# A change to a kernel

A Trainium2 kernel in Tile for eight cores. Each change is traced through the code before it is run; then its result is given, and at the end why.

## The inputs

From the reference program:

~~~python
D_MODEL = 1024
BATCH = 1
SEQ = 1024
DEPTH = 1
CHUNK = 64
Q_BLOCK = 128
SB_HEADS = 8
SB_HEAD_DIM = 64
SB_WIDTH = SB_HEADS * SB_HEAD_DIM
HG_HEADS = 4
HG_HEAD_DIM = 128
HG_WIDTH = HG_HEADS * HG_HEAD_DIM
N_BRANCH = 2
D_FF = 4 * D_MODEL
IN_COLS = 3 * SB_WIDTH + 4 * HG_WIDTH + N_BRANCH * D_MODEL
EPS = 1e-6
kernel_name = "hybrid_stickbreak_hgrn2_gated_merge"
_drawn_inputs = setup_float32
def setup_float32(seed: int = 0) -> dict:
    key = jax.random.key(0)
    ks = jax.random.split(key, 14)
    f32 = jnp.float32
    def nrm(k, shape, fan_in):
        return jax.random.normal(k, shape, f32) * (fan_in ** -0.5)
    return {
        "x": jax.random.normal(ks[0], (BATCH, SEQ, D_MODEL), f32),
        "norm1_g": 1.0 + 0.05 * jax.random.normal(ks[1], (DEPTH, D_MODEL), f32),
        "w_in": nrm(ks[2], (DEPTH, D_MODEL, IN_COLS), D_MODEL),
        "b_gate": 0.05 * jax.random.normal(ks[3], (DEPTH, N_BRANCH * D_MODEL), f32),
        "lb_logits": 0.5 * jax.random.normal(ks[4], (DEPTH + 1, HG_WIDTH), f32),
        "hg_norm_g": 1.0 + 0.05 * jax.random.normal(ks[5], (DEPTH, HG_WIDTH), f32),
        "w_o_sb": nrm(ks[6], (DEPTH, SB_WIDTH, D_MODEL), SB_WIDTH),
        "w_o_hg": nrm(ks[7], (DEPTH, HG_WIDTH, D_MODEL), HG_WIDTH),
        "w_out": nrm(ks[8], (DEPTH, D_MODEL, D_MODEL), D_MODEL),
        "norm2_g": 1.0 + 0.05 * jax.random.normal(ks[9], (DEPTH, D_MODEL), f32),
        "w_ff1": nrm(ks[10], (DEPTH, D_MODEL, D_FF), D_MODEL),
        "w_ff2": nrm(ks[11], (DEPTH, D_FF, D_MODEL), D_FF),
        "final_g": 1.0 + 0.05 * jax.random.normal(ks[12], (D_MODEL,), f32),
    }
def setup_float32(seed=0):
    import zlib
    import numpy as np
    out = dict(_drawn_inputs(seed))
    spreads = {}
    factors = {'b_gate': 6.422, 'lb_logits': 2.921, 'hg_norm_g': 3.533}
    for name, (base, spread) in spreads.items():
        noise = np.random.default_rng([zlib.crc32(name.encode()), seed]).standard_normal(out[name].shape)
        drawn = base * np.exp(spread * noise) if base else spread * noise
        out[name] = __import__('jax').numpy.asarray(drawn.astype(out[name].dtype))
    for name, factor in factors.items():
        out[name] = (out[name] * factor).astype(out[name].dtype)
    return out
def setup_inputs():
    return {k: jnp.asarray(v).astype(jnp.bfloat16) for k, v in setup_float32(0).items()}
~~~

## The kernel

This version passes the check below.

~~~python
from concourse import mybir
import concourse.bass as bass
from concourse.libnrt import get_dma_mask_from_physical, logical_to_physical_core_id
from concourse.replica_groups import CoreAddress
from concourse.masks import make_identity, make_upper_triangular, make_lower_triangular
BF = mybir.dt.bfloat16
F = mybir.dt.float32
AF = mybir.ActivationFunctionType
ALU = mybir.AluOpType
EPS = 1e-6
GROUPS = [list(range(8))]
NEG = -30000.0
CLAMP = 80.0
BIG = 1.0e30
def input_shard_spec():
    return {"x": (None, ("core_a", "core_b", "hbm"), None)}
def kernel(tc, ins, outs):
    nc = tc.nc
    out = outs[0]
    x = ins["x"]
    w_in = ins["w_in"][0]
    pid = nc.partition_id()
    half = pid % 2
    hp = (pid // 2) * 2
    hd = pid // 2
    def sync_dep(later, earlier):
        tc.add_manual_dep(later.ins, earlier.ins.name, mybir.DependencyInfo(mybir.DependencyClass.Sync, mybir.DependencyReason.DATA), reason="pace")
    def order_dep(later, earlier):
        tc.add_manual_dep(later.ins, earlier.ins.name, mybir.DependencyInfo(mybir.DependencyClass.NoSync, mybir.DependencyReason.DATA), reason="order")
    import contextlib
    es = contextlib.ExitStack()
    per = es.enter_context(tc.sbuf_pool(name="per", bufs=1))
    psum = es.enter_context(tc.psum_pool(name="psum", bufs=1))
    def mm_bank(dt=F, n=512):
        return psum.tile([128, n], dt, tag="mm", bufs=2, name="mmb")
    def z_bank():
        return psum.tile([128, 512], F, tag="z", bufs=4, name="zb")
    W1 = per.tile([128, 8, 4096], BF, tag="W1", name="W1")
    WOS = per.tile([128, 4, 1024], BF, tag="WOS", name="WOS")
    WOH = per.tile([128, 4, 1024], BF, tag="WOH", name="WOH")
    WOUT = per.tile([128, 8, 1024], BF, name="WOUT")
    ident = per.tile([128, 128], BF, name="ident")
    ones = per.tile([128, 128], BF, name="ones")
    prmT = per.tile([128, 32], F, name="prmT")
    xT = per.tile([128, 8, 128], BF, name="xT")
    gT_all = per.tile([128, 2, 8, 128], BF, name="gT_all")
    oR = per.tile([128, 2, 4, 128], BF, name="oR")
    epst = per.tile([128, 1], F, name="epst")
    ph1 = tc.sbuf_pool(name="ph1", bufs=1)
    p1 = ph1.__enter__()
    apool = tc.sbuf_pool(name="att", bufs=1)
    ap = apool.__enter__()
    earlyA = tc.sbuf_pool(name="earlyA", bufs=1, side="right")
    pa = earlyA.__enter__()
    earlyB = tc.sbuf_pool(name="earlyB", bufs=1, side="right")
    pe = earlyB.__enter__()
    xnT = pa.tile([128, 8, 8, 128], BF, name="xnT")
    orecv = per.tile([128, 2, 8, 128], BF, name="orecv")
    st_all = per.tile([128, 8, 128], BF, name="st_all")
    ccm = tc.collective(replica_groups=GROUPS, shared_outs=[xnT[:], gT_all[:], orecv[:], st_all[:]], sems=6)
    cc = ccm.__enter__()
    nc.scalar.preload_act_table_set("natural_log_exp_and_others")
    xo = pa.tile([128, 1024], BF, name="xo")
    nc.sync.dma_start(out=xo[:], in_=x[0])
    prm = pa.tile([16, 128], BF, name="prm")
    nc.scalar.dma_start(out=prm[0:8, :], in_=ins["norm1_g"][0].rearrange("(a b) -> a b", b=128))
    nc.scalar.dma_start(out=prm[8:16, :], in_=ins["norm2_g"][0].rearrange("(a b) -> a b", b=128))
    wv3 = w_in.rearrange("(c p) f -> p c f", p=128)
    whi = pa.tile([128, 8, 128], BF, name="whi")
    wh = [pe.tile([128, 8, 128], BF, name="wh%d" % n) for n in range(3)] + [whi]
    wsb = pa.tile([128, 8, 192], BF, name="wsb")
    wg = pa.tile([128, 8, 2, 128], BF, name="wg")
    def load_wh(n):
        off = (1536, 2560, 3072, 2048)[n]
        return nc.sync.dma_start(out=wh[n][:], in_=wv3[:, :, bass.ds(hd * 128 + off, 128)])
    def load_sb(n):
        return nc.sync.dma_start(out=wsb[:, :, n * 64:(n + 1) * 64], in_=wv3[:, :, bass.ds(pid * 64 + n * 512, 64)])
    load_sb(0)
    load_sb(1)
    load_wh(0)
    load_sb(2)
    make_identity(nc, ident[:])
    nc.vector.memset(ones[:], 1.0)
    nc.vector.memset(epst[:], EPS)
    pp = mm_bank(BF, 1024)
    nc.tensor.transpose(pp[:, 0:16], prm[:], ident[0:16, 0:16])
    nc.vector.tensor_copy(prmT[:, 0:16], pp[:, 0:16])
    g1T = prmT[:, 0:8]
    g2T = prmT[:, 8:16]
    xnm = pa.tile([128, 8, 128], BF, name="xnm")
    ss = p1.tile([128, 1], F, name="ss")
    nc.scalar.activation(xnm[:].rearrange("p c f -> p (c f)"), xo[:], AF.Square, accum_out=ss[:])
    rs = p1.tile([128, 1], F, name="rs")
    nc.scalar.activation(rs[:], ss[:], AF.Ln, scale=1.0 / 1024, bias=epst[:])
    nc.scalar.activation(rs[:], rs[:], AF.Exp, scale=-0.5)
    xn = pa.tile([128, 1024], BF, name="xn")
    nc.vector.tensor_scalar(xn[:], xo[:], rs[:], None, op0=ALU.mult)
    pt = mm_bank(BF, 1024)
    for c in range(8):
        nc.tensor.transpose(pt[:, c * 128:(c + 1) * 128], xn[:, c * 128:(c + 1) * 128], ident[:])
    for q in range(2):
        cs = slice(q * 4, q * 4 + 4)
        ev = nc.vector.tensor_tensor(xnm[:, cs, :], pt[:].rearrange("p (c f) -> p c f", f=128)[:, cs, :],
                                g1T[:, cs].unsqueeze(2).to_broadcast([128, 4, 128]), op=ALU.mult)
        inc = cc.remote_dma_broadcast_einops(xnT[:, cs, :, :], xnm[:, cs, :], remote_sem=cc.sems[q], repeat="R p c f -> S p c R f")
    loads = [load_wh(1), load_wh(2), load_wh(3)]
    sync_dep(loads[0], ev)
    for n in range(2):
        loads.append(nc.sync.dma_start(out=wg[:, :, n, :], in_=wv3[:, :, bass.ds(pid * 128 + 3584 + n * 1024, 128)]))
    prm2 = pa.tile([16, 128], BF, name="prm2")
    nc.vector.memset(prm2[:], 0.0)
    nc.gpsimd.dma_start(out=prm2[0:2, :], in_=ins["lb_logits"][:, bass.ds(hd * 128, 128)])
    nc.gpsimd.dma_start(out=prm2[2:4, :], in_=ins["b_gate"][0].rearrange("(a b) -> a b", b=1024)[:, bass.ds(pid * 128, 128)])
    nc.gpsimd.dma_start(out=prm2[4:5, :], in_=ins["hg_norm_g"][0:1, bass.ds(hd * 128, 128)])
    nc.gpsimd.dma_start(out=prm2[8:16, :], in_=ins["final_g"].rearrange("(a b) -> a b", b=128))
    pp = mm_bank(BF, 1024)
    nc.tensor.transpose(pp[:, 0:16], prm2[:], ident[0:16, 0:16])
    nc.vector.tensor_copy(prmT[:, 16:32], pp[:, 0:16])
    lbd = p1.tile([128, 1], F, name="lbd")
    nc.vector.tensor_tensor(lbd[:], prmT[:, 16:17], prmT[:, 17:18], op=ALU.subtract)
    for q in range(2):
        cc.wait_inc(cc.sems[q], inc, acquire=[xnT[:, q * 4:q * 4 + 4, :, :]])
    pt2 = mm_bank(BF, 1024)
    for c in range(8):
        nc.tensor.transpose(pt2[:, c * 128:(c + 1) * 128], xo[:, c * 128:(c + 1) * 128], ident[:])
    nc.scalar.copy(xT[:].rearrange("p c f -> p (c f)"), pt2[:])
    ut = p1.tile([128, 128], BF, name="ut")
    make_upper_triangular(nc, ut[:], val=1.0, diag=False)
    negtri = p1.tile([128, 128], BF, name="negtri")
    make_lower_triangular(nc, negtri[:], val=-1.0, diag=True)
    negm = p1.tile([128, 128], BF, name="negm")
    make_lower_triangular(nc, negm[:], val=NEG, diag=True)
    negones = p1.tile([128, 128], BF, name="negones")
    nc.vector.memset(negones[:], -1.0)
    mb = p1.tile([128, 128], BF, name="mb")
    nc.gpsimd.memset(mb[:], 1.0)
    mb3 = mb[:].rearrange("p (n w) -> p n w", w=8)
    nc.gpsimd.affine_select(out=mb3, in_=mb3, pattern=[[-8, 16], [0, 8]], compare_op=ALU.is_ge, fill=0.0, base=0, channel_multiplier=1)
    nc.gpsimd.affine_select(out=mb3, in_=mb3, pattern=[[8, 16], [1, 8]], compare_op=ALU.is_ge, fill=0.0, base=0, channel_multiplier=-1)
    m8 = p1.tile([128, 128], BF, name="m8")
    nc.gpsimd.memset(m8[:], 0.0)
    m83 = m8[:].rearrange("p (n w) -> p n w", w=16)
    nc.gpsimd.memset(m83[:, :, 8:16], 1.0)
    nc.gpsimd.affine_select(out=m83, in_=m83, pattern=[[-16, 8], [0, 16]], compare_op=ALU.is_ge, fill=0.0, base=0, channel_multiplier=1)
    nc.gpsimd.affine_select(out=m83, in_=m83, pattern=[[16, 8], [0, 16]], compare_op=ALU.is_ge, fill=0.0, base=7, channel_multiplier=-1)
    par = p1.tile([128, 8], F, name="par")
    nc.gpsimd.memset(par[:], 0.0)
    nc.gpsimd.memset(par[:].rearrange("p (a b) -> p a b", b=2)[:, :, 1:2], 1.0)
    flO = p1.tile([128, 1], F, name="flO")
    nc.vector.tensor_copy(flO[:], par[:, bass.ds(pid, 1)])
    flE = p1.tile([128, 1], F, name="flE")
    nc.vector.tensor_scalar(flE[:], flO[:], -1.0, 1.0, op0=ALU.mult, op1=ALU.add)
    def load(dst, src, depth=4):
        d = nc.sync.dma_start(out=dst, in_=src)
        sync_dep(d, loads[-depth])
        loads.append(d)
    def stream(dst, src, piece):
        n = dst.shape[1]
        for a in range(0, n, piece):
            load(dst[:, a:a + piece, :], src[a * 128:(a + piece) * 128, :].rearrange("(a p) f -> p a f", p=128))
    stream(WOS, ins["w_o_sb"][0], 1)
    stream(WOH, ins["w_o_hg"][0], 1)
    stream(WOUT, ins["w_out"][0], 1)
    for a in range(8):
        for hh in range(4):
            load(W1[:, a, hh * 1024:(hh + 1) * 1024], ins["w_ff1"][0, a * 128:(a + 1) * 128, hh * 1024:(hh + 1) * 1024])
    xnf = xnT[:].rearrange("p c a f -> p c (a f)")
    QT = p1.tile([128, 1024], BF, name="QT")
    KT = p1.tile([128, 1024], BF, name="KT")
    nc.vector.memset(KT[64:128, :], 0.0)
    def proj_qk(hh):
        b = mm_bank()
        for c in range(8):
            nc.tensor.matmul(b[:], lhsT=wsb[:, c, 0:128], rhs=xnf[:, c, hh * 512:(hh + 1) * 512], start=(c == 0), stop=(c == 7))
        nc.scalar.activation(QT[:, hh * 512:(hh + 1) * 512], b[:], AF.Copy, scale=0.125)
        nc.vector.tensor_copy(KT[0:64, hh * 512:(hh + 1) * 512], b[64:128, :])
    proj_qk(1)
    osend = p1.tile([128, 2, 8, 128], BF, name="osend")
    nc.vector.memset(osend[:, 0], 0.0)
    incs, exps, pres = [], [None], []
    Sz = [[p1.tile([128, 512], BF, name="Sx%d%d" % (g, j)) for j in range(2)] for g in range(2)]
    for g in range(2):
        for j in range(2):
            nc.vector.memset(Sz[g][j][:], 0.0)
    Ss = [Sz[0][0], Sz[1][0]]
    gsend = p1.tile([128, 2, 8, 128], BF, name="gsend")
    units = [(i, g) for i in range(7, -1, -1) for g in (1, 0) if i < 4 * (g + 1)]
    def pre():
        i, g = units[len(pres)]
        lo = max(0, i * 128 - g * 512)
        r = slice(lo, 512)
        qs = slice(g * 512 + lo, g * 512 + 512)
        z = z_bank()
        nc.tensor.matmul(z[:, r], lhsT=KT[:, i * 128:(i + 1) * 128], rhs=QT[:, qs], start=True, stop=True)
        e = ap.tile([128, 512], F, tag="ze", bufs=2, name="e")
        nc.scalar.activation(e[:, r], z[:, r], AF.Exp)
        exps[0] = nc.scalar.activation(e[:, r], e[:, r], AF.Ln, bias=1.0)
        sp = ap.tile([128, 512], BF, tag="sp", bufs=4, name="sp")
        nc.vector.scalar_tensor_tensor(sp[:, r], e[:, r], 80.0, z[:, r], op0=ALU.min, op1=ALU.max)
        if i * 128 >= g * 512:
            nc.vector.tensor_tensor(sp[:, lo:lo + 128], sp[:, lo:lo + 128], ut[:], op=ALU.mult)
        pres.append((z, sp))
    for _ in range(4):
        pre()
    xh = pe.tile([128, 8, 4, 128], BF, name="xh")
    for q in range(4):
        cs = slice(q * 2, q * 2 + 2)
        nc.vector.tensor_copy(xh[:, cs, :, :], xnT[:, cs, bass.ds(half * 4, 4), :])
    xhf = xh[:].rearrange("p c a f -> p c (a f)")
    lb = p1.tile([128, 1], F, name="lb")
    omlb = p1.tile([128, 1], F, name="omlb")
    romlb = p1.tile([128, 1], F, name="romlb")
    rlb = p1.tile([128, 1], F, name="rlb")
    for t_, r_, sc_ in ((lb, rlb, -1.0), (omlb, romlb, 1.0)):
        nc.scalar.activation(r_[:], lbd[:], AF.Exp, scale=sc_)
        nc.vector.tensor_scalar(r_[:], r_[:], 1.0, None, op0=ALU.add)
        nc.vector.reciprocal(t_[:], r_[:])
    def proj_h(n):
        b = mm_bank()
        for c in range(8):
            nc.tensor.matmul(b[:], lhsT=wh[n][:, c, :], rhs=xhf[:, c, :], start=(c == 0), stop=(c == 7))
        return b
    def expo(b, scale, name):
        t = pe.tile([128, 512], F, tag="sg", bufs=3, name=name)
        nc.scalar.activation(t[:], b[:], AF.Exp, scale=scale)
        return t
    pf = proj_h(0)
    sf = expo(pf, -1.0, "sf")
    nc.vector.tensor_scalar(sf[:], sf[:], 1.0, None, op0=ALU.add)
    nc.vector.reciprocal(sf[:], sf[:])
    lf = pe.tile([128, 512], F, name="lf")
    nc.scalar.activation(lf[:], sf[:], AF.Ln, scale=omlb[:], bias=lb[:])
    Bx = p1.tile([128, 513], F, name="Bx")
    nc.gpsimd.memset(Bx[:, 0:1], 0.0)
    nc.vector.tensor_tensor_scan(Bx[:, 1:513], ones[:, 0:1].to_broadcast([128, 512]), lf[:], 0.0, op0=ALU.mult, op1=ALU.add)
    B = Bx[:, 1:513]
    sk = expo(pf, 1.0, "sk")
    kT = p1.tile([128, 512], BF, name="kT")
    nc.vector.tensor_scalar(sk[:], sk[:], 1.0, romlb[:], op0=ALU.add, op1=ALU.mult)
    nc.vector.reciprocal(sk[:], sk[:])
    nc.vector.tensor_copy(kT[:], sk[:])
    pq = proj_h(1)
    sq_ = expo(pq, -1.0, "sq_")
    nc.vector.tensor_scalar(sq_[:], sq_[:], 1.0, None, op0=ALU.add)
    nc.vector.reciprocal(sq_[:], sq_[:])
    qT = p1.tile([128, 512], BF, name="qT")
    nc.vector.tensor_tensor(qT[:], pq[:], sq_[:], op=ALU.mult)
    vp = p1.tile([128, 8, 128], BF, name="vp")
    b = mm_bank()
    for tb in (7, 6, 5, 4, 3, 2, 1, 0):
        for c in range(8):
            nc.tensor.matmul(b[:, tb * 64:(tb + 1) * 64], lhsT=xnT[:, c, tb, :], rhs=wsb[:, c, 128:192], start=(tb == 7 and c == 0), stop=(c == 7), skip_group_check=True)
    b3 = b[:].rearrange("p (a f) -> p a f", f=64)
    nc.vector.tensor_scalar(vp[:, :, 0:64], b3, flE[:], None, op0=ALU.mult)
    nc.vector.tensor_scalar(vp[:, :, 64:128], b3, flO[:], None, op0=ALU.mult)
    proj_qk(0)
    iv = p1.tile([128, 4, 128], BF, name="iv")
    b = mm_bank()
    for tb in range(4):
        for c in range(8):
            last_proj = nc.tensor.matmul(b[:, tb * 128:(tb + 1) * 128], lhsT=xh[:, c, tb, :], rhs=whi[:, c, :], start=(tb == 0 and c == 0), stop=(c == 7), skip_group_check=True)
    nc.vector.tensor_copy(iv[:].rearrange("p a f -> p (a f)"), b[:])
    pg = proj_h(2)
    sg_ = expo(pg, -1.0, "sg_")
    nc.vector.tensor_scalar(sg_[:], sg_[:], 1.0, None, op0=ALU.add)
    nc.vector.reciprocal(sg_[:], sg_[:])
    ggT = p1.tile([128, 512], BF, name="ggT")
    nc.vector.scalar_tensor_tensor(ggT[:], pg[:], prmT[:, 20:21], sg_[:], op0=ALU.mult, op1=ALU.mult)
    earlyB.__exit__(None, None, None)
    wk = tc.sbuf_pool(name="wk", bufs=1, reuse_waits="tile")
    wp = wk.__enter__()
    def hgrn():
        sT = p1.tile([128, 4, 128], BF, name="sT")
        def expmul(args, src, name, clamp=None, scale=1.0):
            E = wp.tile([128, 512], BF, tag="E", bufs=3, name="E")
            nc.scalar.activation(E[:], args, AF.Exp, scale=scale)
            o = wp.tile([128, 512], BF, tag=name, name=name)
            nc.vector.tensor_tensor(o[:], E[:], src[:], op=ALU.mult)
            return o
        Bv = B.rearrange("p (n w) -> p n w", w=128)
        D = wp.tile([128, 512], F, tag="D", bufs=3, name="D")
        nc.gpsimd.tensor_tensor(D[:].rearrange("p (n w) -> p n w", w=128), Bv, Bv[:, :, 127:128].to_broadcast([128, 4, 128]), op=ALU.subtract)
        ki = expmul(D[:], kT, "ki", scale=-1.0)
        D = wp.tile([128, 512], F, tag="D", bufs=3, name="D")
        st = Bx[:, 0:512].rearrange("p (n w) -> p n w", w=128)[:, :, 0:1]
        nc.vector.tensor_tensor(D[:].rearrange("p (n w) -> p n w", w=128), Bv, st.to_broadcast([128, 4, 128]), op=ALU.subtract)
        qi = expmul(D[:], qT, "qi")
        qG = expmul(B, qT, "qG")
        dec = p1.tile([128, 4], F, name="dec")
        nc.scalar.activation(dec[:], D[:].rearrange("p (n w) -> p n w", w=128)[:, :, 127], AF.Exp)
        yield
        pk = mm_bank(BF, 1024)
        for c in range(4):
            nc.tensor.transpose(pk[:, c * 128:(c + 1) * 128], ki[:, c * 128:(c + 1) * 128], ident[:])
        kd = p1.tile([128, 512], BF, name="kd")
        nc.scalar.copy(kd[:], pk[:, 0:512])
        pkv = mm_bank()
        for c in range(4):
            nc.tensor.matmul(pkv[:, c * 128:(c + 1) * 128], lhsT=kd[:, c * 128:(c + 1) * 128], rhs=iv[:, c, :], start=(c == 0), stop=True, skip_group_check=True)
        S = p1.tile([128, 4, 128], F, name="S")
        Sb = p1.tile([128, 4, 128], BF, name="Sb")
        nc.vector.tensor_copy(S[:, 0, :], pkv[:, 0:128])
        for c in range(1, 4):
            nc.vector.scalar_tensor_tensor(S[:, c, :], S[:, c - 1, :], dec[:, c:c + 1], pkv[:, c * 128:(c + 1) * 128], op0=ALU.mult, op1=ALU.add)
        nc.vector.tensor_copy(Sb[:], S[:])
        inc = cc.remote_dma_broadcast_einops(st_all[:], Sb[:, 3, :], remote_sem=cc.sems[2], repeat="R p f -> S p R f")
        cc.wait_inc(cc.sems[2], inc, acquire=[st_all[:]])
        Sin = p1.tile([128, 128], BF, name="Sin")
        nc.vector.tensor_scalar(Sin[:], st_all[:, bass.ds(hp, 1), :].rearrange("p a f -> p (a f)"), flO[:], None, op0=ALU.mult)
        yield
        Xs = []
        for h in (64, 32, 16, 8):
            w = 2 * h
            n = 512 // w
            D = wp.tile([128, 512], F, tag="D", bufs=3, name="D")
            Bv = B.rearrange("p (n w) -> p n w", w=w)
            (nc.gpsimd if h in (32, 8) else nc.vector).tensor_tensor(D[:].rearrange("p (n w) -> p n w", w=w), Bv, Bv[:, :, h - 1:h].to_broadcast([128, n, w]), op=ALU.subtract)
            E = wp.tile([128, 512], BF, tag="E", bufs=3, name="E")
            Dv = D[:].rearrange("p (n w) -> p n w", w=w)
            Ew = E[:].rearrange("p (n w) -> p n w", w=w)
            nc.scalar.activation(Ew[:, :, 0:h], Dv[:, :, 0:h], AF.Exp, scale=-1.0)
            nc.scalar.activation(Ew[:, :, h:w], Dv[:, :, h:w], AF.Exp)
            X = wp.tile([128, 512], BF, tag="X%d" % h, name="X")
            Xv = X[:].rearrange("p (n w) -> p n w", w=w)
            Ev = E[:].rearrange("p (n w) -> p n w", w=w)
            nc.vector.tensor_tensor(Xv[:, :, 0:h], Ev[:, :, 0:h], kT[:].rearrange("p (n w) -> p n w", w=w)[:, :, 0:h], op=ALU.mult)
            nc.vector.tensor_tensor(Xv[:, :, h:w], Ev[:, :, h:w], qT[:].rearrange("p (n w) -> p n w", w=w)[:, :, h:w], op=ALU.mult)
            Xs.append(X)
            if h == 32:
                yield
        yield
        Bv = B.rearrange("p (n w) -> p n w", w=8)
        D = wp.tile([128, 512], F, tag="D", bufs=3, name="D")
        nc.vector.tensor_tensor(D[:].rearrange("p (n w) -> p n w", w=8), Bv, Bv[:, :, 3:4].to_broadcast([128, 64, 8]), op=ALU.subtract)
        nc.vector.tensor_scalar(D[:], D[:], CLAMP, -CLAMP, op0=ALU.min, op1=ALU.max)
        qb = expmul(D[:], qT, "qb")
        kb = expmul(D[:], kT, "kb", scale=-1.0)
        yield
        pb = mm_bank()
        for c in range(4):
            cs = slice(c * 128, (c + 1) * 128)
            nc.tensor.matmul(pb[:, cs], lhsT=kb[:, cs], rhs=qb[:, cs], start=(c == 0), stop=True, skip_group_check=True)
        t1 = wp.tile([128, 512], F, tag="D", bufs=3, name="t1")
        nc.vector.tensor_scalar(t1[:], pb[:], BIG, -BIG, op0=ALU.min, op1=ALU.max)
        t1b = wp.tile([128, 4, 128], BF, tag="E", bufs=3, name="t1b")
        nc.vector.tensor_tensor(t1b[:], t1[:].rearrange("p (c f) -> p c f", f=128), mb[:].unsqueeze(1).to_broadcast([128, 4, 128]), op=ALU.mult)
        p8 = mm_bank()
        for c in range(4):
            cs = slice(c * 128, (c + 1) * 128)
            nc.tensor.matmul(p8[:, cs], lhsT=Xs[3][:, cs], rhs=Xs[3][:, cs], start=(c == 0), stop=True, skip_group_check=True)
        t8 = wp.tile([128, 4, 128], BF, tag="E", bufs=3, name="t8")
        nc.vector.tensor_tensor(t8[:], p8[:].rearrange("p (c f) -> p c f", f=128), m8[:].unsqueeze(1).to_broadcast([128, 4, 128]), op=ALU.mult)
        nc.vector.tensor_tensor(sT[:], t1b[:], t8[:], op=ALU.add)
        yield
        for X, h in zip(Xs[:3], (64, 32, 16)):
            pl = mm_bank()
            for c in range(4):
                cs = slice(c * 128, (c + 1) * 128)
                nc.tensor.matmul(pl[:, cs], lhsT=X[:, cs], rhs=X[:, cs], start=(c == 0), stop=True, skip_group_check=True)
            plv = pl[:].rearrange("p (c f) -> p c f", f=128)
            for j in range(64 // h):
                s0 = j * 2 * h
                nc.vector.tensor_copy(sT[s0:s0 + h, :, s0 + h:s0 + 2 * h], plv[s0:s0 + h, :, s0 + h:s0 + 2 * h])
        yield
        po = mm_bank()
        for c in range(4):
            cs = slice(c * 128, (c + 1) * 128)
            nc.tensor.matmul(po[:, cs], lhsT=iv[:, c, :], rhs=sT[:, c, :], start=(c == 0), stop=False, skip_group_check=True)
            if c > 0:
                nc.tensor.matmul(po[:, cs], lhsT=Sb[:, c - 1, :], rhs=qi[:, cs], start=False, stop=False, skip_group_check=True)
        nc.tensor.matmul(po[:], lhsT=Sin[:], rhs=qG[:], start=False, stop=True, skip_group_check=True)
        osq = wp.tile([128, 512], BF, tag="E", bufs=3, name="osq")
        nc.scalar.activation(osq[:], po[:], AF.Square)
        pn = mm_bank()
        nc.tensor.matmul(pn[:], lhsT=ones[:], rhs=osq[:], start=True, stop=True)
        orr = wp.tile([128, 512], F, tag="D", bufs=3, name="orr")
        nc.scalar.activation(orr[:], pn[:], AF.Ln, scale=1.0 / 128, bias=epst[:])
        nc.scalar.activation(orr[:], orr[:], AF.Exp, scale=-0.5)
        og = wp.tile([128, 512], F, tag="D", bufs=3, name="og")
        nc.vector.tensor_tensor(og[:], orr[:], ggT[:], op=ALU.mult)
        nc.vector.tensor_tensor(osend[:, 0, bass.ds(half * 4, 4), :], po[:].rearrange("p (c f) -> p c f", f=128), og[:].rearrange("p (c f) -> p c f", f=128), op=ALU.mult)
        inc_o = cc.remote_dma_broadcast_einops(orecv[:, 0], osend[:, 0], remote_sem=cc.sems[4], rearrange="R p S f -> S p R f")
        incs.append(inc_o)
        yield
    oT = [None, psum.tile([128, 512], F, tag="oT1", name="oT")]
    def attn():
        for u, (i, g) in enumerate(units):
            z, sp = pres[u]
            if oT[g] is None:
                oT[g] = psum.tile([128, 512], F, tag="oT0", name="oT")
            lo = max(0, i * 128 - g * 512)
            diag = i * 128 >= g * 512
            r = slice(lo, 512)
            nc.tensor.matmul(z[:, r], lhsT=negtri[:], rhs=sp[:, r], start=False, stop=False, skip_group_check=True)
            first = i == 4 * g + 3
            if diag:
                nc.tensor.matmul(z[:, lo:lo + 128], lhsT=ident[:], rhs=negm[:], start=False, stop=first, skip_group_check=True)
            if not first:
                lo2 = lo + 128 if diag else 0
                nc.tensor.matmul(z[:, lo2:512], lhsT=negones[:], rhs=Ss[g][:, lo2:512], start=False, stop=True, skip_group_check=True)
            wt = ap.tile([128, 512], BF, tag="wt", bufs=2, name="wt")
            exps[0] = nc.scalar.activation(wt[:, r], z[:, r], AF.Exp)
            if i > 0:
                sn = Sz[g][1] if Ss[g] is Sz[g][0] else Sz[g][0]
                nc.vector.tensor_tensor(sn[:, r], Ss[g][:, r], sp[:, r], op=ALU.add)
                Ss[g] = sn
            nc.tensor.matmul(oT[g][:, r], lhsT=vp[:, i, :], rhs=wt[:, r], start=first, stop=(i == 0), skip_group_check=True)
            if len(pres) < len(units):
                pre()
            yield
    def gate(n, hh):
        b = psum.tile([128, 512], F, tag="oT0", name="gb")
        for c in range(8):
            m_ = nc.tensor.matmul(b[:], lhsT=wg[:, c, n, :], rhs=xnf[:, c, hh * 512:(hh + 1) * 512], start=(c == 0), stop=(c == 7))
            order_dep(m_, last_proj)
        nc.scalar.activation(gsend[:, n, hh * 4:hh * 4 + 4, :], b[:].rearrange("p (c f) -> p c f", f=128), AF.Identity, bias=prmT[:, 18 + n:19 + n])
    def gates():
        for n in range(2):
            for hh in range(2):
                gate(n, hh)
                if n == 1 and hh == 1:
                    incs.append(cc.remote_dma_broadcast_einops(gT_all[:], gsend[:], remote_sem=cc.sems[3], rearrange="R p n S f -> S p n R f"))
                yield
    gens = {"u": attn(), "h": hgrn(), "g": gates()}
    for step in "hugugughghuhuhuhuhu":
        next(gens[step])
    for gen in gens.values():
        for _ in gen:
            pass
    earlyA.__exit__(None, None, None)
    pw = es.enter_context(tc.sbuf_pool(name="pw", bufs=1, side="right", reuse_waits="tile"))
    W2a = pw.tile([128, 16, 1024], BF, name="W2a")
    stream(W2a, ins["w_ff2"][0][0:2048], 1)
    for g in range(2):
        nc.vector.tensor_copy(osend[:, 1, g * 4:g * 4 + 4, :], oT[g][:].rearrange("p (c f) -> p c f", f=128))
    inc_o = cc.remote_dma_broadcast_einops(orecv[:, 1], osend[:, 1], remote_sem=cc.sems[5], rearrange="R p S f -> S p R f")
    ov = orecv[:].rearrange("p n (a b) f -> p n a b f", b=2)
    cc.wait_inc(cc.sems[3], incs[0], acquire=[gT_all[:]])
    for n, sem in ((0, 4), (1, 5)):
        cc.wait_inc(cc.sems[sem], inc_o, acquire=[orecv[:, n]])
        nc.vector.tensor_tensor(oR[:, n], ov[:, n, :, 0, :], ov[:, n, :, 1, :], op=ALU.add)
    ccm.__exit__(None, None, None)
    wk.__exit__(None, None, None)
    apool.__exit__(None, None, None)
    ph1.__exit__(None, None, None)
    p2 = es.enter_context(tc.sbuf_pool(name="ph2", bufs=1))
    W2b = p2.tile([128, 16, 1024], BF, name="W2b")
    stream(W2b, ins["w_ff2"][0][2048:4096], 1)
    gS = gT_all
    for n in range(2):
        i_ = nc.scalar.activation(gS[:, n], gT_all[:, n], AF.Sigmoid)
        order_dep(i_, exps[0])
    order_dep(nc.scalar.preload_act_table_set("natural_log_exp_and_others"), i_)
    mT = p2.tile([128, 8, 128], BF, name="mT")
    def wo(W, n, jj, b):
        for j in range(4):
            for k in range(4):
                col = (jj * 4 + j) * 128
                nc.tensor.matmul(b[:, j * 128:(j + 1) * 128], lhsT=W[:, k, col:col + 128], rhs=oR[:, n, k, :], start=(j == 0 and k == 0), stop=(k == 3), skip_group_check=True)
        t = p2.tile([128, 512], BF, tag="mt%d" % n, bufs=2, name="t")
        nc.vector.tensor_tensor(t[:], b[:], gS[:, 1 - n, jj * 4:jj * 4 + 4, :].rearrange("p a f -> p (a f)"), op=ALU.mult)
        return t
    ts = [wo(WOH, 0, jj, z_bank()) for jj in range(2)]
    for jj in range(2):
        t = wo(WOS, 1, jj, z_bank())
        nc.vector.tensor_tensor(mT[:, jj * 4:jj * 4 + 4, :].rearrange("p a f -> p (a f)"), ts[jj][:], t[:], op=ALU.add)
    hT = p2.tile([128, 8, 128], F, name="hT")
    hg = p2.tile([128, 8, 128], BF, name="hg")
    for jj in range(2):
        b = mm_bank()
        for j in range(4):
            for k in range(8):
                col = (jj * 4 + j) * 128
                nc.tensor.matmul(b[:, j * 128:(j + 1) * 128], lhsT=WOUT[:, k, col:col + 128], rhs=mT[:, k, :], start=(j == 0 and k == 0), stop=(k == 7), skip_group_check=True)
        js = slice(jj * 4, jj * 4 + 4)
        nc.vector.tensor_tensor(hT[:, js, :], b[:].rearrange("p (c f) -> p c f", f=128), xT[:, js, :], op=ALU.add)
        nc.vector.tensor_tensor(hg[:, js, :], hT[:, js, :], g2T[:, js].unsqueeze(2).to_broadcast([128, 4, 128]), op=ALU.mult)
    sqh = orecv[:, 0]
    bst = mm_bank()
    for jj in range(2):
        js = slice(jj * 4, jj * 4 + 4)
        nc.scalar.activation(sqh[:, js, :], hT[:, js, :], AF.Square)
    for j in range(8):
        nc.tensor.matmul(bst[:, 0:128], lhsT=ones[:], rhs=sqh[:, j, :], start=(j == 0), stop=(j == 7))
    rb = p2.tile([128, 1, 128], F, name="rb")
    nc.scalar.activation(rb[:, 0, :], bst[:, 0:128], AF.Ln, scale=1.0 / 1024, bias=epst[:])
    nc.scalar.activation(rb[:], rb[:], AF.Exp, scale=-0.5)
    aT = p2.tile([128, 32, 128], BF, name="aT")
    for m4 in range(8):
        b = z_bank()
        for j in range(4):
            for k in range(8):
                col = (m4 * 4 + j) * 128
                nc.tensor.matmul(b[:, j * 128:(j + 1) * 128], lhsT=W1[:, k, col:col + 128], rhs=hg[:, k, :], start=(j == 0 and k == 0), stop=(k == 7), skip_group_check=True)
        r = p2.tile([128, 4, 128], F, tag="rl", bufs=2, name="r")
        nc.vector.scalar_tensor_tensor(r[:], b[:].rearrange("p (c f) -> p c f", f=128), 0.0, rb[:].to_broadcast([128, 4, 128]), op0=ALU.max, op1=ALU.mult)
        nc.scalar.activation(aT[:, m4 * 4:m4 * 4 + 4, :], r[:], AF.Square)
    fin = per.tile([64, 2, 8, 1024], BF, tag="W1", name="fin")
    ccm = tc.collective(replica_groups=GROUPS, shared_outs=[fin[:]], sems=2)
    cc = ccm.__enter__()
    cc.wait_entry_barrier(synchronizes=[fin[:]])
    def gather(hf):
        for arm in tc.SwitchCoreId([mybir.EngineType.Pool, mybir.EngineType.SP], n=128):
            r = arm.logical % 8
            base = arm.logical - r
            dst = logical_to_physical_core_id(base, 0)
            if r:
                peer = CoreAddress.from_physical(dst)
                cc.remote_dma(fin[:, hf, r, :], fin[:, hf, 0, :], remote_sem=cc.sems[hf], pid=peer.pnc, routing_id=peer.rid,
                              dma_engine_mask=get_dma_mask_from_physical(arm.pa.phys, dst))
            else:
                total = sum(bin(get_dma_mask_from_physical(logical_to_physical_core_id(base + k, 0), dst)).count("1") for k in range(1, 8))
                cc.wait_inc(cc.sems[hf], total, acquire=[fin[:, hf]])
                nc.sync.dma_start(out=out[0].rearrange("(r h p) f -> h p r f", h=2, p=64)[hf], in_=fin[:, hf])
    for hf in range(2):
        ts = slice(hf * 64, hf * 64 + 64)
        yT = p2.tile([128, 8, 64], F, tag="yT", bufs=2, name="yT")
        sqy = p2.tile([128, 8, 64], BF, tag="sqy", bufs=2, name="sqy")
        for jj in range(2):
            b = z_bank()
            for j in range(4):
                col = (jj * 4 + j) * 128
                for k in range(32):
                    nc.tensor.matmul(b[:, j * 64:(j + 1) * 64], lhsT=(W2a if k < 16 else W2b)[:, k % 16, col:col + 128], rhs=aT[:, k, ts], start=(j == 0 and k == 0), stop=(k == 31), skip_group_check=True)
            js = slice(jj * 4, jj * 4 + 4)
            nc.vector.tensor_tensor(yT[:, js, :], b[:, 0:256].rearrange("p (c f) -> p c f", f=64), hT[:, js, ts], op=ALU.add)
            nc.scalar.activation(sqy[:, js, :], yT[:, js, :], AF.Square)
        bs = mm_bank()
        for j in range(8):
            nc.tensor.matmul(bs[:, 0:64], lhsT=ones[:], rhs=sqy[:, j, :], start=(j == 0), stop=(j == 7))
        nc.vector.tensor_tensor(yT[:], yT[:], prmT[:, 24:32].unsqueeze(2).to_broadcast([128, 8, 64]), op=ALU.mult)
        ry = p2.tile([128, 1, 64], F, tag="ry", bufs=2, name="ry")
        nc.scalar.activation(ry[:, 0, :], bs[:, 0:64], AF.Ln, scale=1.0 / 1024, bias=epst[:])
        nc.scalar.activation(ry[:], ry[:], AF.Exp, scale=-0.5)
        yo = p2.tile([128, 8, 64], BF, tag="yo", bufs=1, name="yo")
        pt = mm_bank(BF, 1024)
        for jj in range(2):
            js = slice(jj * 4, jj * 4 + 4)
            nc.vector.tensor_tensor(yo[:, js, :], yT[:, js, :], ry[:].to_broadcast([128, 4, 64]), op=ALU.mult)
            for j in range(jj * 4, jj * 4 + 4):
                nc.tensor.transpose(pt[0:64, j * 128:(j + 1) * 128], yo[:, j, :], ident[:])
        nc.scalar.copy(fin[:, hf, 0, 0:512], pt[0:64, 0:512])
        nc.vector.tensor_copy(fin[:, hf, 0, 512:1024], pt[0:64, 512:1024])
        gather(hf)
    ccm.__exit__(None, None, None)
    es.close()
~~~

## The check

Each version is built for the chip and then run in the instruction-level simulator with its race detector on. The run must end, and the outputs must be finite and agree with the reference within bounds. A version can fail by a data race, a semaphore race, a deadlock, NaN or inf, wrong values, a read of memory that it has not written, or a refusal by the build. The simulator fills memory that was never written with NaN and refuses most reads of bytes that still belong to an earlier tile. Tile gives a tile its slot at its first write; tiles of one tag take their slots in the order in which the code first writes them, while other ready work may be reordered; a deadlock over slots is found when the kernel is built. The race detector takes semaphore waits and drains, with what follows from them, as order. Queue order serves between TensorE's matmuls and transposes, except in the row-tile case below; on another engine it does not order a compute instruction's write after an earlier compute instruction's read, whatever the distance. It also counts as data races, when nothing orders them, two engines on one PSUM bank and 32-partition quadrant, reads included; two matmuls from different row tiles of one tiling mode into one bank and quadrant; and two Pool instructions in which different Q7 cores both read or both write the same 16 partitions, the cores being counted from each operand's start partition. A wait on an engine's compute instruction covers its earlier compute instructions. Most reads of SBUF or PSUM bytes last written under another tensor's name are refused, padding included.

## Change 1, to the kernel above

~~~diff
--- before.py
+++ after.py
@@ -202,49 +202,6 @@
         pres.append((z, sp))
     for _ in range(4):
         pre()
-    xh = pe.tile([128, 8, 4, 128], BF, name="xh")
-    for q in range(4):
-        cs = slice(q * 2, q * 2 + 2)
-        nc.vector.tensor_copy(xh[:, cs, :, :], xnT[:, cs, bass.ds(half * 4, 4), :])
-    xhf = xh[:].rearrange("p c a f -> p c (a f)")
-    lb = p1.tile([128, 1], F, name="lb")
-    omlb = p1.tile([128, 1], F, name="omlb")
-    romlb = p1.tile([128, 1], F, name="romlb")
-    rlb = p1.tile([128, 1], F, name="rlb")
-    for t_, r_, sc_ in ((lb, rlb, -1.0), (omlb, romlb, 1.0)):
-        nc.scalar.activation(r_[:], lbd[:], AF.Exp, scale=sc_)
-        nc.vector.tensor_scalar(r_[:], r_[:], 1.0, None, op0=ALU.add)
-        nc.vector.reciprocal(t_[:], r_[:])
-    def proj_h(n):
-        b = mm_bank()
-        for c in range(8):
-            nc.tensor.matmul(b[:], lhsT=wh[n][:, c, :], rhs=xhf[:, c, :], start=(c == 0), stop=(c == 7))
-        return b
-    def expo(b, scale, name):
-        t = pe.tile([128, 512], F, tag="sg", bufs=3, name=name)
-        nc.scalar.activation(t[:], b[:], AF.Exp, scale=scale)
-        return t
-    pf = proj_h(0)
-    sf = expo(pf, -1.0, "sf")
-    nc.vector.tensor_scalar(sf[:], sf[:], 1.0, None, op0=ALU.add)
-    nc.vector.reciprocal(sf[:], sf[:])
-    lf = pe.tile([128, 512], F, name="lf")
-    nc.scalar.activation(lf[:], sf[:], AF.Ln, scale=omlb[:], bias=lb[:])
-    Bx = p1.tile([128, 513], F, name="Bx")
-    nc.gpsimd.memset(Bx[:, 0:1], 0.0)
-    nc.vector.tensor_tensor_scan(Bx[:, 1:513], ones[:, 0:1].to_broadcast([128, 512]), lf[:], 0.0, op0=ALU.mult, op1=ALU.add)
-    B = Bx[:, 1:513]
-    sk = expo(pf, 1.0, "sk")
-    kT = p1.tile([128, 512], BF, name="kT")
-    nc.vector.tensor_scalar(sk[:], sk[:], 1.0, romlb[:], op0=ALU.add, op1=ALU.mult)
-    nc.vector.reciprocal(sk[:], sk[:])
-    nc.vector.tensor_copy(kT[:], sk[:])
-    pq = proj_h(1)
-    sq_ = expo(pq, -1.0, "sq_")
-    nc.vector.tensor_scalar(sq_[:], sq_[:], 1.0, None, op0=ALU.add)
-    nc.vector.reciprocal(sq_[:], sq_[:])
-    qT = p1.tile([128, 512], BF, name="qT")
-    nc.vector.tensor_tensor(qT[:], pq[:], sq_[:], op=ALU.mult)
     vp = p1.tile([128, 8, 128], BF, name="vp")
     b = mm_bank()
     for tb in (7, 6, 5, 4, 3, 2, 1, 0):
@@ -253,23 +210,58 @@
     b3 = b[:].rearrange("p (a f) -> p a f", f=64)
     nc.vector.tensor_scalar(vp[:, :, 0:64], b3, flE[:], None, op0=ALU.mult)
     nc.vector.tensor_scalar(vp[:, :, 64:128], b3, flO[:], None, op0=ALU.mult)
-    proj_qk(0)
+    xh = pe.tile([128, 8, 4, 128], BF, name="xh")
+    for q in range(4):
+        cs = slice(q * 2, q * 2 + 2)
+        nc.vector.tensor_copy(xh[:, cs, :, :], xnT[:, cs, bass.ds(half * 4, 4), :])
+    xhf = xh[:].rearrange("p c a f -> p c (a f)")
+    lb = p1.tile([128, 1], F, name="lb")
+    omlb = p1.tile([128, 1], F, name="omlb")
+    for t_, sc_ in ((lb, -1.0), (omlb, 1.0)):
+        nc.scalar.activation(t_[:], lbd[:], AF.Exp, scale=sc_)
+        nc.vector.tensor_scalar(t_[:], t_[:], 1.0, None, op0=ALU.add)
+        nc.vector.reciprocal(t_[:], t_[:])
+    def proj_h(n):
+        b = mm_bank()
+        for c in range(8):
+            nc.tensor.matmul(b[:], lhsT=wh[n][:, c, :], rhs=xhf[:, c, :], start=(c == 0), stop=(c == 7))
+        xc = pe.tile([128, 512], F, tag="xc", bufs=2, name="xc")
+        nc.vector.tensor_scalar(xc[:], b[:], -CLAMP, None, op0=ALU.max)
+        en = pe.tile([128, 512], F, tag="en", bufs=1, name="en")
+        nc.scalar.activation(en[:], xc[:], AF.Exp, scale=-1.0)
+        sg = pe.tile([128, 512], F, tag="sg", bufs=2, name="sg")
+        nc.scalar.activation(sg[:], en[:], AF.Ln, bias=1.0)
+        nc.scalar.activation(sg[:], sg[:], AF.Exp, scale=-1.0)
+        return xc, en, sg
+    kT = p1.tile([128, 512], BF, name="kT")
+    qT = p1.tile([128, 512], BF, name="qT")
+    ggT = p1.tile([128, 512], BF, name="ggT")
+    Bx = p1.tile([128, 513], F, name="Bx")
+    nc.gpsimd.memset(Bx[:, 0:1], 0.0)
+    B = Bx[:, 1:513]
     iv = p1.tile([128, 4, 128], BF, name="iv")
-    b = mm_bank()
-    for tb in range(4):
-        for c in range(8):
-            last_proj = nc.tensor.matmul(b[:, tb * 128:(tb + 1) * 128], lhsT=xh[:, c, tb, :], rhs=whi[:, c, :], start=(tb == 0 and c == 0), stop=(c == 7), skip_group_check=True)
-    nc.vector.tensor_copy(iv[:].rearrange("p a f -> p (a f)"), b[:])
-    pg = proj_h(2)
-    sg_ = expo(pg, -1.0, "sg_")
-    nc.vector.tensor_scalar(sg_[:], sg_[:], 1.0, None, op0=ALU.add)
-    nc.vector.reciprocal(sg_[:], sg_[:])
-    ggT = p1.tile([128, 512], BF, name="ggT")
-    nc.vector.scalar_tensor_tensor(ggT[:], pg[:], prmT[:, 20:21], sg_[:], op0=ALU.mult, op1=ALU.mult)
-    earlyB.__exit__(None, None, None)
+    def hproj():
+        _, en, sg = proj_h(0)
+        nc.scalar.activation(B, sg[:], AF.Ln, scale=omlb[:], bias=lb[:])
+        nc.vector.scalar_tensor_tensor(kT[:], en[:], omlb[:], sg[:], op0=ALU.mult, op1=ALU.mult)
+        nc.vector.tensor_tensor_scan(Bx[:, 1:513], ones[:, 0:1].to_broadcast([128, 512]), B, 0.0, op0=ALU.mult, op1=ALU.add)
+        yield
+        xc, _, sg = proj_h(1)
+        nc.vector.tensor_tensor(qT[:], xc[:], sg[:], op=ALU.mult)
+        yield
+        b = mm_bank()
+        for tb in range(4):
+            for c in range(8):
+                nc.tensor.matmul(b[:, tb * 128:(tb + 1) * 128], lhsT=xh[:, c, tb, :], rhs=whi[:, c, :], start=(tb == 0 and c == 0), stop=(c == 7), skip_group_check=True)
+        nc.vector.tensor_copy(iv[:].rearrange("p a f -> p (a f)"), b[:])
+        yield
+        xc, _, sg = proj_h(2)
+        nc.vector.scalar_tensor_tensor(ggT[:], xc[:], prmT[:, 20:21], sg[:], op0=ALU.mult, op1=ALU.mult)
+        yield
     wk = tc.sbuf_pool(name="wk", bufs=1, reuse_waits="tile")
-    wp = wk.__enter__()
+    wps = []
     def hgrn():
+        wp = wps[0]
         sT = p1.tile([128, 4, 128], BF, name="sT")
         def expmul(args, src, name, clamp=None, scale=1.0):
             E = wp.tile([128, 512], BF, tag="E", bufs=3, name="E")
@@ -382,12 +374,10 @@
         inc_o = cc.remote_dma_broadcast_einops(orecv[:, 0], osend[:, 0], remote_sem=cc.sems[4], rearrange="R p S f -> S p R f")
         incs.append(inc_o)
         yield
-    oT = [None, psum.tile([128, 512], F, tag="oT1", name="oT")]
+    oT = [psum.tile([128, 512], F, tag="oT%d" % g, name="oT") for g in range(2)]
     def attn():
         for u, (i, g) in enumerate(units):
             z, sp = pres[u]
-            if oT[g] is None:
-                oT[g] = psum.tile([128, 512], F, tag="oT0", name="oT")
             lo = max(0, i * 128 - g * 512)
             diag = i * 128 >= g * 512
             r = slice(lo, 512)
@@ -409,10 +399,9 @@
                 pre()
             yield
     def gate(n, hh):
-        b = psum.tile([128, 512], F, tag="oT0", name="gb")
+        b = mm_bank()
         for c in range(8):
-            m_ = nc.tensor.matmul(b[:], lhsT=wg[:, c, n, :], rhs=xnf[:, c, hh * 512:(hh + 1) * 512], start=(c == 0), stop=(c == 7))
-            order_dep(m_, last_proj)
+            nc.tensor.matmul(b[:], lhsT=wg[:, c, n, :], rhs=xnf[:, c, hh * 512:(hh + 1) * 512], start=(c == 0), stop=(c == 7))
         nc.scalar.activation(gsend[:, n, hh * 4:hh * 4 + 4, :], b[:].rearrange("p (c f) -> p c f", f=128), AF.Identity, bias=prmT[:, 18 + n:19 + n])
     def gates():
         for n in range(2):
@@ -421,9 +410,15 @@
                 if n == 1 and hh == 1:
                     incs.append(cc.remote_dma_broadcast_einops(gT_all[:], gsend[:], remote_sem=cc.sems[3], rearrange="R p n S f -> S p n R f"))
                 yield
-    gens = {"u": attn(), "h": hgrn(), "g": gates()}
-    for step in "hugugughghuhuhuhuhu":
-        next(gens[step])
+    gens = {"p": hproj(), "u": attn(), "h": hgrn(), "g": gates()}
+    for step in "zpupupupuwhuhuguhguhguhugh":
+        if step == "z":
+            proj_qk(0)
+        elif step == "w":
+            earlyB.__exit__(None, None, None)
+            wps.append(wk.__enter__())
+        else:
+            next(gens[step])
     for gen in gens.values():
         for _ in gen:
             pass
~~~

### Trace

1. The diff, in order.
 - Hunk 1: the block from `xh` to `qT` leaves its place before `vp`.
 - Hunk 2: after `vp`, `xh` returns. `lb` and `omlb` are computed in place, and `rlb`, `romlb` and `lf` go. `proj_h` now returns `xc, en, sg` (tags xc×2, en×1, sg×2 in `pe`). `kT`, `qT`, `ggT`, `Bx`, `iv` are filled by a generator `hproj()`. The calls `proj_qk(0)` and `earlyB.__exit__` leave this place, and `last_proj` goes.
 - Hunk 3: `wps` with `wp = wps[0]` inside `hgrn`.
 - Hunk 4: both `oT` tiles are made up front.
 - Hunk 5: `gate` takes `mm_bank()` instead of tag oT0, without `order_dep`.
 - Hunk 6: the generator table and the string "zpupupupuwhuhuguhguhguhugh".

2. Does the string run every generator far enough, and no further? It has 4 p, and `hproj` has 4 yields, so no StopIteration arises. It has 4+6 = 10 u. The units are (7,1),(6,1),(5,1),(4,1),(3,1),(3,0),(2,1),(2,0),(1,1),(1,0),(0,1),(0,0), so there are 12 yields and 2 are left to the drain. It has 6 h against 8 yields (after `dec`, `Sin`, the loop at 32, the loop end, `kb`, the `sT` add, the `pl` copies, `incs.append`). It has 4 g against 4 yields. The drain goes p, u, h, g. `wps.append` at "w" precedes the first h, so `wps[0]` exists.

3. Is `incs[0]` still the gate increment? The fourth g appends the count for `sems[3]`; the eighth h comes in the drain and appends the count for `sems[4]`. Thus `cc.wait_inc(cc.sems[3], incs[0], ...)` still takes the gate's value. The sends keep the order sems 2 (second h), 3, 4, 5, each on its own semaphore. No semaphore gained another incrementer.

4. Who writes QT and KT before `pre()` reads them? The four early `pre()` calls take (7,1) to (4,1): KT columns 512..1023 and QT columns from 512, from `proj_qk(1)`. The first `pre()` inside `attn` is (3,1), KT columns 384..511. It needs `proj_qk(0)`, which "z" emits before any u. The first g=0 read is (3,0), also later. `nc.vector.memset(KT[64:128, :], 0.0)` covers the lower rows. This closes.

5. Are `vp` inputs ready in the new place? `xnT` is acquired by both `cc.wait_inc` calls, `wsb[:, c, 128:192]` comes from `load_sb(2)`, and `flE`/`flO` come from earlier. `attn` reads `vp` only from u on.

6. `hproj`, first trip. `xc` is a VectorE max from PSUM, one PSUM input. ScalarE writes `en` = exp(-xc), at most e^80 ≈ 5.5e34, finite in fp32. Then `sg` = Ln(1+en) and Exp(-·), which is 1/(1+en), the sigmoid. `B` receives Ln(omlb·sg + lb), the old `lf`. `kT` = en·omlb·sg = omlb/(1+e^x), which the old reciprocal of `(1+e^x)*romlb` gave. Here lb = 1/(1+e^-lbd) and omlb = 1/(1+e^lbd), unchanged in value. The in-place `t_` chain goes from ScalarE to VectorE on one tile, and Tile puts its semaphores between its instructions.

7. Does the in-place scan read overwritten values? `nc.vector.tensor_tensor_scan(Bx[:, 1:513], ..., B, 0.0, ...)` has output and second input at identical addresses. Element k is consumed before result k can be formed. The Trainium skill's overlap warning on VectorE concerns partially overlapping single-source operations in the 2-port modes; this has two tensor inputs, and the overlap is exact. The other input `ones` starts at partition 0 too, so no quadrants differ. `Bx[:, 0:1]` is set by the Pool memset and read later through `st`.

8. Second and third trips. `qT` = xc·sg, `ggT` = xc·prmT[:,20:21]·sg: the same products, with the clamp at -80 changing only values whose sigmoid is about 1e-35. `en` has one slot: `proj_h(1)` writes en1 after en0's readers, the Ln and the `kT` product, both coded earlier. xc2 takes xc0's slot, whose last reader is the first Exp; sg2 takes sg0's, last read by Ln into `B` and by `kT`. No reader of an old slot depends on a new one, so no cycle appears.

9. PSUM: mm 2 banks, z 4, oT0 and oT1 one each, 8 in all; the 1024-wide BF tile is also 2 KiB. Can `gate` on mm deadlock? Each gate tile is written by eight matmuls and read by one ScalarE activation inside one step. `hproj` tiles are released by `xc` or the `iv` copy. No `hgrn` tile lives over a yield. The only pair needed together is `po` with `pn`, with no mm tile first written between them and exactly two slots. In the gate group, the `start` at c=0 clears a bank nobody else holds. `oT0` now has a single tile, so its accumulation from (3,0) to (0,0) is undisturbed. This closes.

10. z and sp slots: u=0 uses z0/sp0 fully, the exp into `wt` and the `sn` add included, before `pre()` writes the fifth. The four-deep rotation holds through u=7, the last to call `pre()`.

11. Is earlyB dead at "w"? `wh`, `xh` and the xc/en/sg tiles are used only in the four p steps. `whi`, `wg`, `xnT` lie in earlyA, which exits after the drain. earlyB is the top of the right-hand stack, and `wk` is entered right after its exit, with `reuse_waits="tile"`. In `wk` every E, D, X tile is written in full before its reads; the two halves 0:h and h:w cover each E.

12. Space while earlyB is live, bytes per partition, tiles padded to 32.
 - per: 65536+8192+8192+16384+256+256+128+2048+4096+2048+32+4096+2048 = 113312.
 - ph1: small constants 1728; QT/KT, osend, Sz, gsend 16384; lb and omlb 64; Bx 2080; kT, qT, vp, iv, ggT 6144; sT, dec, kd, S, Sb, Sin 5408; total 31808.
 - att: 4096+4096+2048 = 10240.
 - earlyA: 16384+2048+256+2048+3072+4096+256+2048+2048 = 32256.
 - earlyB: wh 6144, xh 8192, xc 4096, en 2048, sg 4096 = 24576 (it was 22528).

 The sum is 212192. The Trainium skill's SBUF page gives 224 KiB less 16 KiB of DMA scratch, about 208 KiB. That leaves about 600 bytes, against about 2,600 before. It fits on this count, though constants the builder may place are not printed. After "w", `wk` takes 3072+3072+6144+4096+2048 = 18432, less than earlyB.

13. Leftover names: `last_proj`, `romlb`, `rlb`, `lf` have no remaining use. `order_dep` is still used for the sigmoids with `exps[0]`. Without `order_dep`, a gate matmul may move earlier, but its data dependencies on `wg` and `xnT` remain.

14. Weighing. No ordering, slot or value fault remains. The tightest place is the space sum, which closes with about 600 bytes to spare. The riskiest new access is the in-place scan over `B`, closed by the identical addresses of output and input in `Bx[:, 1:513]`. The forecast is a pass, with a refusal for space as the leading residue.

Verdict before the run: it passes the check (chance of passing: 85 in 100).

### Result

The version passed the check.

## Why change 1 passed

A near version read memory that it had not written, or went out of bounds:

~~~text
concourse.bass_interp.WorkerFailure: Worker process crashed during simulation: 1 (exit code 1), 2 (exit code 1), 3 (exit code 1), 4 (exit code 1), 5 (exit code 1), 6 (exit code 1), 7 (exit code 1), 8 (exit code 1)
Worker 1 raised RuntimeError: Attempt to read data for sbuf tensor KT_288 (id: 44) accessed memory that's partially uninitialized
(The other workers' errors are in this exception's `raised`, and on stderr.)
~~~

From that version to this one:

~~~diff
--- before.py
+++ after.py
@@ -412,5 +412,5 @@
                 yield
     gens = {"p": hproj(), "u": attn(), "h": hgrn(), "g": gates()}
-    for step in "puzpupupuwhuhuguhguhguhugh":
+    for step in "zpupupupuwhuhuguhguhguhugh":
         if step == "z":
             proj_qk(0)
~~~

The easiest place to break was the moved `proj_qk(0)`. The change takes it out of straight-line code and makes it step "z" of the string. In `attn`, the first `u` handles unit (7,1) and then, since four entries of `pres` are fewer than twelve units, runs `pre()` for the fifth unit, (3,1). That reads `KT[:, i * 128:(i + 1) * 128]` with i = 3, columns 384 to 511. `proj_qk(1)` filled only columns 512 to 1023 of rows 0 to 63; the memset covers rows 64 to 127.

In "zpupupupuw..." the z comes before every u, so `nc.vector.tensor_copy(KT[0:64, ...])` for the lower half is traced before that read, and Tile orders the read after it.

The near version has "puzpupu...": its first u precedes z. Columns 384 to 511 then hold only the memset rows, which fits the message's "partially uninitialized" on `KT_288`. The message names no instruction, but only `pre()` reads `KT`, and its call for (3,1) is the only one traced before z that reads columns below 512, so the reader is that call's matmul.

The deciding rule comes from the code and the message: Tile follows the traced order, so a write traced after a read cannot supply it.

On a chip. No chip run of this version is shown, and a pass in the simulator leaves that open.

The trace in hindsight. The forecast was right. Step 4 decided it: it found that the first `pre()` inside `attn` is (3,1), reading KT columns 384..511, and that "z" stands before any u. The near version fails on that very dependency.

One label in it is wrong: step 1 counts six hunks where the diff has five, since the `wps` lines belong to the second. Nothing else rests on that count, and no other step fails. Recounts agree: 10 u, 6 h, 4 g and 4 p in the string; 12 units; 212192 bytes against about 212,800, about 600 left; 18432 for `wk`.

Step 12 left open unprinted builder constants; the pass shows the kernel fits. The pass also bears out step 7's in-place scan, in the simulator only. Step 14 ranks that scan as the riskiest access, while the near version shows the z order to be a real break point, already closed in step 4.

To carry over. When straight-line producer code becomes a step in a generator schedule string, find the first consumer step that reads ahead, such as a lookahead `pre()`, and check that the producer's letter precedes it for exactly the columns read.
